# A change to a kernel

A Trainium2 kernel in Tile. Each change is traced through the code before it is run; then its result is given, and at the end why.

## The inputs

From the reference program:

~~~python
D_MODEL = 1024
BATCH = 1
SEQ = 512
DEPTH = 1
HEAD_DIM = 64
A_HEADS = 8
A_KV_HEADS = 2
B_HEADS = 8
B_KV_HEADS = 2
WINDOW = 128
BLOCK = 128
GRID_W = 64
ROPE_THETA = 10000.0
N_EXPERTS = 32
TOP_K = 4
D_FF = 1024
MOE_BLOCK = 128
SWIGLU_LIMIT = 7.0
SWIGLU_ALPHA = 1.702
LN_EPS = 1e-5
RMS_EPS = 1e-6
NEG_INF = -1e30
DN_ALPHA = (2.0 * DEPTH) ** 0.25
DN_BETA = (8.0 * DEPTH) ** -0.25
A_Q = A_HEADS * HEAD_DIM
A_KV = A_KV_HEADS * HEAD_DIM
B_Q = B_HEADS * HEAD_DIM
B_KV = B_KV_HEADS * HEAD_DIM
IN_SPLITS = (A_Q, A_KV, A_KV, B_Q, B_KV, B_KV, D_MODEL, D_MODEL)
IN_WIDTH = sum(IN_SPLITS)
IN_OFFSETS = tuple(int(o) for o in np.cumsum(IN_SPLITS)[:-1])
ALIBI_SLOPES = tuple(2.0 ** (-8.0 * (h + 1) / A_HEADS) for h in range(A_HEADS))
kernel_name = "hybrid_window_grid_attn_moe_deepnorm"
_drawn_inputs = setup_inputs
def setup_inputs(seed: int = 0) -> dict:
    key = jax.random.key(seed)
    ks = jax.random.split(key, 24)
    def nrm(k, shape, scale):
        return jax.random.normal(k, shape, jnp.float32) * scale
    col_scale = jnp.concatenate([
        jnp.ones((A_Q + A_KV,), jnp.float32), jnp.full((A_KV,), DN_BETA, jnp.float32),
        jnp.ones((B_Q + B_KV,), jnp.float32), jnp.full((B_KV,), DN_BETA, jnp.float32),
        jnp.ones((2 * D_MODEL,), jnp.float32)])
    return {
        "x": nrm(ks[0], (BATCH, SEQ, D_MODEL), 1.0),
        "ln0_g": 1.0 + nrm(ks[1], (D_MODEL,), 0.02),
        "ln0_b": nrm(ks[2], (D_MODEL,), 0.02),
        "w_in": nrm(ks[3], (DEPTH, D_MODEL, IN_WIDTH), D_MODEL ** -0.5) * col_scale,
        "a_sink": nrm(ks[4], (DEPTH, A_HEADS), 0.5),
        "b_q_norm": 1.0 + nrm(ks[5], (DEPTH, HEAD_DIM), 0.02),
        "b_k_norm": 1.0 + nrm(ks[6], (DEPTH, HEAD_DIM), 0.02),
        "w_branch_a": nrm(ks[7], (DEPTH, A_Q, D_MODEL), A_Q ** -0.5),
        "w_branch_b": nrm(ks[8], (DEPTH, B_Q, D_MODEL), B_Q ** -0.5),
        "w_out": nrm(ks[9], (DEPTH, D_MODEL, D_MODEL), D_MODEL ** -0.5 * DN_BETA),
        "ln1_g": 1.0 + nrm(ks[10], (DEPTH, D_MODEL), 0.02),
        "ln1_b": nrm(ks[11], (DEPTH, D_MODEL), 0.02),
        "w_router": nrm(ks[12], (DEPTH, D_MODEL, N_EXPERTS), D_MODEL ** -0.5),
        "b_router": nrm(ks[13], (DEPTH, N_EXPERTS), 0.01),
        "w_gate": nrm(ks[14], (DEPTH, N_EXPERTS, D_MODEL, D_FF), D_MODEL ** -0.5),
        "b_gate": nrm(ks[15], (DEPTH, N_EXPERTS, D_FF), 0.01),
        "w_up": nrm(ks[16], (DEPTH, N_EXPERTS, D_MODEL, D_FF), D_MODEL ** -0.5 * DN_BETA),
        "b_up": nrm(ks[17], (DEPTH, N_EXPERTS, D_FF), 0.01),
        "w_down": nrm(ks[18], (DEPTH, N_EXPERTS, D_FF, D_MODEL), D_FF ** -0.5 * DN_BETA),
        "b_down": nrm(ks[19], (DEPTH, N_EXPERTS, D_MODEL), 0.01),
        "ln2_g": 1.0 + nrm(ks[20], (DEPTH, D_MODEL), 0.02),
        "ln2_b": nrm(ks[21], (DEPTH, D_MODEL), 0.02),
    }
def setup_inputs(seed=0):
    import zlib
    import numpy as np
    out = dict(_drawn_inputs(seed))
    spreads = {}
    factors = {'a_sink': 26.327,
     'b_q_norm': 8.0,
     'b_k_norm': 8.0,
     'w_branch_b': 2.699,
     'b_router': 4.655,
     'b_gate': 27.399,
     'b_up': 33.217,
     'b_down': 8.0,
     'ln2_g': 8.728,
     'ln2_b': 8.124}
    for name, (base, spread) in spreads.items():
        noise = np.random.default_rng([zlib.crc32(name.encode()), seed]).standard_normal(out[name].shape)
        drawn = base * np.exp(spread * noise) if base else spread * noise
        out[name] = jnp.asarray(drawn.astype(out[name].dtype))
    for name, factor in factors.items():
        out[name] = (out[name] * factor).astype(out[name].dtype)
    return out
~~~

## The kernel

This version passes the check below. Parts that the changes do not touch are left out, as marked.

~~~python
import math
from contextlib import ExitStack
from itertools import chain
import concourse.bass as bass
import concourse.tile as tile
from concourse import mybir
from concourse._compat import with_exitstack
from concourse.bass import ds
F32 = mybir.dt.float32
F32R = mybir.dt.float32r
BF16 = mybir.dt.bfloat16
I32 = mybir.dt.int32
U32 = mybir.dt.uint32
AF = mybir.ActivationFunctionType
OP = mybir.AluOpType
AX = mybir.AxisListType
PSUM = bass.MemoryType.PSUM
DRAM = bass.MemoryType.DRAM
DM = 1024
T = 512
NT = T // 128
# ... lines 22 to 24 left out
NE = 32
# ... lines 26 to 34 left out
C_ID, C_IE, C_KB, C_RK, C_CAP, C_P, C_PM, C_IH, C_PH, C_KC, C_END = 0, 128, 160, 192, 224, 256, 257, 259, 260, 261, 262
SMALL = {e: e in (1, 27, 30, 31) or 2 <= e <= 24 and e % 2 == 0 for e in range(NE)} | {"o": False}
CAP = [64 if SMALL[e] else 128 for e in range(NE)]
class Stream:
# ... lines 39 to 46 left out
    def add(self, shape, load, halves):
# ... lines 48 to 62 left out
    def pump(self, at):
        self.load()
        while self.split < len(self.halves) and self.split <= min(at + self.look, self.limit):
# ... lines 66 to 76 left out
            self.low.tensor_tensor(l, src, h.bitcast(F32), op=OP.subtract)
# ... lines 78 to 94 left out
def hybrid_attention_moe(ctx: ExitStack, tc: tile.TileContext, x, ln0_g, ln0_b, w_in, a_sink, b_q_norm, b_k_norm,
# ... lines 96 to 116 left out
    ps = pool("ps", space=PSUM)
# ... lines 118 to 124 left out
    def split_to(h, l, src):
        nc.scalar.activation(h, src, AF.Copy)
        nc.vector.tensor_tensor(l, src, h.bitcast(F32), op=OP.subtract)
# ... lines 128 to 133 left out
    con = keep.tile([128, C_END], F32, name="con")
    ident = con[:, C_ID:C_ID + 128]
# ... lines 136 to 138 left out
    nc.sync.dma_start(con, consts)
# ... lines 140 to 143 left out
    nc.sync.dma_start(sink[:, 0], a_sink.to_broadcast([128, NH]))
    wi = w_in.rearrange("(k p) c -> p k c", p=128)
    def in_chunk(c0, mode):
# ... lines 147 to 152 left out
        return list(st.add((8, 256), load, halves))
# ... lines 154 to 160 left out
    for c in range(4):
# ... lines 162 to 165 left out
        h_br += st.add((8, 256), load, [(lambda r, i=i: r[:, 4 * i:4 * i + 4], hl((4, 256))) for i in range(2)])
    h_wo = []
    for c in range(4):
        v = w_out.rearrange("(k p) c -> p k c", p=128)[:, 2 * c:2 * c + 2]
        h_wo += st.add((2, DM), lambda raw, v=v: nc.sync.dma_start(raw, v),
# ... lines 171 to 179 left out
    def expert_chunks(w, e, ahead=False, behind=None):
        r = []
        for c in range(4):
            def load(raw, c=c):
                v = w[0, ds(expert_at(e), 1)]
                if SMALL[e]:
# ... lines 186 to 192 left out
            halves = [(lambda q, i=i: q[:, i:i + 1], None if SMALL[e] else hl((1, DM))) for i in range(2)]
            if behind is not None:
                r += st.use(behind + c, halves)
            else:
                r += st.add((2, DM), load, [] if ahead else halves)
        return r
    def load_gb(raw):
        for i, v in enumerate((ln2_g, ln2_b)):
            nc.sync.dma_start(raw[:, i], v.to_broadcast([128, DM]))
# ... lines 202 to 206 left out
    for e in range(NE + 1):
# ... lines 208 to 216 left out
        if e == NE - 1:
            before_y = len(st.chunks)
            h_g2 = st.add((2, DM), load_gb, [(lambda q: q, None)])[0]
            h_rank = {(r, q): st.add((2, DM), load_rank(r, q), [(lambda v: v, None)])[0]
                      for q in range(2) for r in range(4)}
    st.load()
    def rstd_of(r, var, s, eps):
# ... lines 224 to 227 left out
        nc.vector.tensor_scalar(v, var, s, eps, op0=OP.mult, op1=OP.add)
        nc.vector.reciprocal(r, v)
# ... lines 230 to 232 left out
        nc.vector.scalar_tensor_tensor(r, q, 1.5, r, op0=OP.add, op1=OP.mult)
# ... lines 234 to 250 left out
    def table(f):
        r = keep.tile([128, 1], F32, name="table", bufs=2)
        nc.scalar.activation(r, con[:, :1], f)
# ... lines 254 to 261 left out
    for i in range(2):
        for t, (r, nmr) in enumerate(stats):
            z = two(acc[:, t])[i]
            if t % 2:
                nc.vector.tensor_scalar(z, z, r, nmr, op0=OP.mult, op1=OP.add)
            else:
                nc.scalar.activation(z, z, AF.Identity, bias=nmr, scale=r)
    p = ps.tile([128, 32], F32, name="pp", bufs=2)
# ... lines 270 to 272 left out
    def h_turn(k):
        p = ps.tile([128, T], F32, name="s", bufs=3)
# ... lines 275 to 278 left out
        if k % 3 == 0:
            nc.vector.tensor_scalar(f, p, g, b, op0=OP.mult, op1=OP.add)
# ... lines 281 to 283 left out
        return lambda: nc.vector.tensor_tensor(hTL[:, k], f, hTH[:, k].bitcast(F32), op=OP.subtract)
    def proj_t(half, done):
        wh, wl = st.get(half)
        p = ps.tile([128, T], F32, name="pp", bufs=2)
# ... lines 288 to 293 left out
    def proj_k(halves, done, tag, bufs):
        p = [ps.tile([128, 2, 256], F32, name=tag, bufs=bufs) for _ in range(2)]
# ... lines 296 to 310 left out
    def key_stack(p, kk):
# ... lines 312 to 315 left out
        for g in range(2):
            a, b = halves64(g)
            nc.vector.tensor_tensor(kk[a, 2 + g], p[a], kk[a, g].bitcast(F32), op=OP.subtract)
            nc.vector.tensor_tensor(kk[b, 2 + g], p[a], kk[a, g].bitcast(F32), op=OP.subtract)
    def q_stack(p, q, h):
# ... lines 321 to 323 left out
        for g in range(2):
            a, b = halves64(g)
            nc.vector.tensor_tensor(q[b, h + g], p[a], q[a, h + g].bitcast(F32), op=OP.subtract)
    def att_scores(q, kk, pair, qb, banded, scale=None):
# ... lines 328 to 331 left out
        for i in range(2):
            h = 2 * pair + i
            s = ps.tile([128, T], F32, name="s", bufs=3)[:, :w]
# ... lines 335 to 338 left out
            if banded:
                c = (k0 - qb + 1) * 128
                nc.vector.tensor_tensor_reduce(e, s, bias[h][:, c:c + w], 1.0, sink[:, 1, h:h + 1], op0=OP.add,
                                               op1=OP.max, accum_out=mx[:, i:i + 1])
            else:
                nc.vector.reduce_max(mx[:, i:i + 1], s, AX.X)
# ... lines 345 to 352 left out
        if banded:
            es = hd.tile([128, 2], F32, name="es", bufs=3)
            nc.vector.tensor_tensor(es, sink[:, 0, 2 * pair:2 * pair + 2], nm, op=OP.add)
        sm = hd.tile([128, 2], F32, name="sm", bufs=3)
        for i in range(2):
            sc = SCALE if scale is None else scale[:, qb, 2 * pair + i:2 * pair + i + 1]
            nc.scalar.activation(P[i], S[i], AF.Exp, bias=nm[:, i:i + 1], scale=sc, accum_out=sm[:, i:i + 1])
        if banded:
            nc.scalar.activation(es, es, AF.Exp)
        return P, sm, es, k0, k1, g
    def att_divide(P, sm, es, *more):
        if es is not None:
            nc.vector.tensor_tensor(sm, sm, es, op=OP.add)
        nc.vector.reciprocal(sm, sm)
# ... lines 367 to 369 left out
    def att_turn(banded, P, k0, k1, g):
        PT = []
        for i, e in enumerate(P):
            p = ps.tile([128, NT, 128], F32, name="pt", bufs=2)
# ... lines 374 to 387 left out
    def attention(q, kk, v, oT, banded, prep=None, scale=None):
        units = [(qb, pair) for qb in range(NT) for pair in range(4)]
        S, U, po = {}, {}, None
        for n in range(len(units) + 2):
# ... lines 392 to 399 left out
            if n >= 2:
                ob, pair = units[n - 2]
                if pair == 0:
                    po = ps.tile([128, 4, 128], F32, name="o")
# ... lines 404 to 419 left out
    def v_turn(vt):
        p2 = ps.tile([128, NT, 128], F32, name="s", bufs=3)
# ... lines 422 to 424 left out
    pv = [ps.tile([128, T], F32, name="pt", bufs=2) for _ in range(2)]
# ... lines 426 to 451 left out
    table(AF.Exp)
# ... lines 453 to 459 left out
    for i in range(4):
        nc.gpsimd.dma_start(Y[i * T:(i + 1) * T].rearrange("(p r) d -> p (r d)", p=128),
                            zero[:, None].to_broadcast([128, 8, T]))
# ... lines 463 to 476 left out
    nc.gpsimd.dma_start(qkn[:, 0], b_q_norm.to_broadcast([128, HD]))
    nc.gpsimd.dma_start(qkn[:, 1], b_k_norm.to_broadcast([128, HD]))
# ... lines 479 to 481 left out
    for i in range(2):
        nc.vector.tensor_tensor(tab[i][:, :, 0], ropes[:, :, 0], qkn[:, i:i + 1].to_broadcast([128, NT, HD]), op=OP.mult)
# ... lines 484 to 492 left out
    def mean_square(dst, src):
# ... lines 494 to 496 left out
        nc.vector.reduce_sum(dst, d, AX.X)
    def rotate(eng, src, scale, i, t):
# ... lines 499 to 501 left out
        if scale is not None:
            eng.tensor_tensor(src, src, scale[:, :, None].to_broadcast(bc), op=OP.mult)
        for a in range(2):
            o, s_ = (v.rearrange("p n (h a d) -> p n h a d", a=2, d=16) for v in (u, src))
            w = tab[i][:, t, 1].rearrange("p (h a d) -> p h a d", a=2, d=16)[:, None, :, a]
            eng.tensor_tensor(o[:, :, :, a], s_[:, :, :, 1 - a], w.to_broadcast([128, n, 2, 16]), op=OP.mult)
        eng.tensor_tensor(src, src, tab[i][:, t, 0][:, None].to_broadcast(bc), op=OP.mult)
        eng.tensor_tensor(src, src, u, op=OP.add)
    sq = {}
    def q_done(c):
        def done(t, p):
# ... lines 513 to 517 left out
            if c:
                nc.vector.reduce_sum(rs[:, t, 0:8], sq[t].rearrange("p (n d) -> p n d", d=HD), AX.X)
        return done
    parts = {}
    def k_parts(t):
        d = parts["k", t] = hd.tile([128, 2, 2, 2, HD], F32R, name="kp", bufs=2)
        src = rk[:, t][:, :, None].to_broadcast([128, 2, 2, HD])
        nc.scalar.activation(d[:, :, 0], src, AF.Copy)
        nc.vector.tensor_tensor(d[:, :, 1], src, d[:, :, 0].bitcast(F32), op=OP.subtract)
    def k_turn(t):
        d = parts.pop(("k", t))
        p = ps.tile([128, 4, 128], F32R, name="pt", bufs=2)
# ... lines 530 to 533 left out
    def q_parts(t):
        parts[t] = []
        for i in range(2):
# ... lines 537 to 539 left out
            nc.vector.tensor_tensor(d[:, :, 1], r, d[:, :, 0].bitcast(F32), op=OP.subtract)
            parts[t].append(d)
    def q_turn(t):
        for i, d in enumerate(parts.pop(t)):
            p = ps.tile([128, 4, 128], F32R, name="pt", bufs=2)
# ... lines 545 to 576 left out
    table(AF.Exp)
# ... lines 578 to 606 left out
    for cc in range(4):
        for i, g in enumerate((gA, gB)):
            wh, wl = st.get(h_br[2 * cc + i])
            for c in (2 * cc, 2 * cc + 1):
                nc.scalar.activation(g[c], g[c], AF.Sigmoid)
                p = ps.tile([128, T], F32, name="s", bufs=3)
# ... lines 613 to 616 left out
        for c in (2 * cc, 2 * cc + 1):
            m = hd.tile([128, T], F32, name="f", bufs=2)
            nc.vector.tensor_tensor(m, gA[c], gB[c], op=OP.add)
            h, l = hd.tile([128, T], F32R, name=f"ga{c}"), hd.tile([128, T], F32R, name=f"gb{c}")
            nc.scalar.activation(h, m, AF.Copy, scale=1.0 / ALPHA)
            nc.vector.scalar_tensor_tensor(l, m, 1.0 / ALPHA, h.bitcast(F32), op0=OP.mult, op1=OP.subtract)
            M.append((h, l))
    for n, v in (("g1", ln1_g), ("b1", ln1_b)):
        for i in range(2):
            gv[n, i] = hd.tile([128, T], F32, name="P", bufs=4)
            nc.gpsimd.dma_start(gv[n, i], v[:, i * 512:i * 512 + 512].to_broadcast([128, 512]))
    wr = hd.tile([128, 2, KT, NE], F32, name="tab")
    nc.gpsimd.dma_start(wr[:, 0], w_router[0].rearrange("(k p) e -> p k e", p=128))
    nc.vector.tensor_tensor(wr[:, 1], wr[:, 0], cols[:, 2][:, :, None].to_broadcast([128, KT, NE]), op=OP.mult)
    cb = hd.tile([128, NE], F32, name="cb")
    nc.gpsimd.dma_start(cb, b_router.to_broadcast([128, NE]))
    p = ps.tile([128, NE], F32, name="o")
    for k in range(KT):
        nc.tensor.matmul(p, cols[:, 3, k:k + 1].to_broadcast([128, 128]), wr[:, 0, k], start=k == 0, stop=k == KT - 1)
    nc.vector.tensor_tensor(cb, p, cb, op=OP.add)
    iota_e = con[:, C_IE:C_IE + NE]
# ... lines 638 to 656 left out
    def z_turn(t):
        zt[t] = []
        for i in range(2):
            p = ps.tile([128, 4, 128], F32, name="pp", bufs=2)
# ... lines 661 to 664 left out
    def route(t):
        p = ps.tile([128, NE], F32, name="pp", bufs=2)
        for k in range(KT):
            nc.tensor.matmul(p, zt[t][k // 4][:, k % 4], wr[:, 1, k], start=k == 0, stop=k == KT - 1)
        nc.vector.tensor_tensor(lg[:, t], p, cb, op=OP.add)
        nc.vector.max(m8[:, t], lg[:, t])
        nc.vector.memset(m8[:, t, 4:], 3e38)
        nc.vector.match_replace(hot[:, t], m8[:, t], lg[:, t], -3e38)
        nc.vector.tensor_tensor(hotb[:, t], lg[:, t], hot[:, t], op=OP.not_equal)
    def affine(t):
        for i in range(2):
            a, eng = acc[:, t, i * 512:i * 512 + 512], nc.gpsimd
            eng.tensor_tensor(a, z[t][i], gv["g1", i], op=OP.mult)
            eng.tensor_tensor(a, a, gv["b1", i], op=OP.add)
        nc.gpsimd.dma_start(h1d[t * 128:t * 128 + 128], acc[:, t])
    def find(d, places, ts, eng, small=False):
        for t in ts:
            eng.tensor_scalar(d[:, t], cnt64 if small else cnt1, places[:, t:t + 1], None, op0=OP.is_equal)
    def places(t):
        p = ps.tile([128, NE], F32, name="pt", bufs=2)
        for u in range(t + 1):
            nc.tensor.matmul(p, tri if u == t else ones, hotb[:, u], start=u == 0, stop=u == t)
        nc.vector.scalar_tensor_tensor(posp[:, t], p, 1.0, hotb[:, t], op0=OP.add, op1=OP.mult)
        nc.vector.tensor_scalar(hot0[:, t], cnt1, posp[:, t, 0:1], None, op0=OP.is_equal)
# ... lines 689 to 692 left out
    oo = [[ps.tile([128, T], F32, name=n, bufs=b) for _ in range(2)] for n, b in (("pp", 2), ("pt", 2), ("s", 3))]
    oo.append([ps.tile([128, T], F32, name=n, bufs=b) for n, b in (("s", 3), ("o", 1))])
# ... lines 695 to 700 left out
    lg, hot = lh[:, 0], lh[:, 1]
    m8 = rp.tile([128, NT, 8], F32, name="m8")
    hotb = rp.tile([128, NT, NE], BF16, name="hotb")
    od = hd.tile([128, 2, 128], F32, name="PT", bufs=2)
    nc.gpsimd.dma_start(od, order)
    to = rp.tile([128, 2, 128], BF16, name="to")
# ... lines 707 to 712 left out
    posp = rp.tile([128, NT, NE], F32, name="posp")
    def hots_of(places, eng=nc.vector, n=0, pool=rp, small=False):
        d = pool.tile([128, NT, 128], BF16, name=f"hots{n % 2}")
        if places is not None:
            find(d, places, range(NT), eng, small)
        return d
    hots = {}
# ... lines 720 to 722 left out
    def selectors(turns, e0, e1):
        for h in range(2):
            nc.vector.tensor_scalar(es[:, h, e0:e1], turns[:, e0:e1], con[:, C_PM + h:C_PM + h + 1], None,
                                    op0=OP.is_equal)
    selectors(iota_e, 0, 1)
    raws = []
    for i in range(4):
        raws.append(hd.tile([128, T], F32, name=("u", "v", "f", "f")[i], bufs=(1, 1, 2, 2)[i])[:32])
        nc.gpsimd.dma_start(raws[i], (b_gate, b_up)[i // 2][0][:, i % 2 * T:i % 2 * T + T])
    def biases(i):
        if i > 1:
            nc.vector.tensor_scalar(raws[i], raws[i], 1.0, None, op0=OP.add)
        q = i % 2 * 64
        split_to(bgu[q:q + 32, i // 2], bgu[q + 32:q + 64, i // 2], raws[i])
    st.limit = h_wo[7]
    for k in range(4):
        w = st.get(h_wo[k])
        biases(k)
        for t in range(NT):
            mix(t, oo[t], k, w, False)
    wk = {k: st.get(h_wo[k]) for k in range(4, KT)}
    aux = rp.tile([128, NT, NE, 6], BF16, name="aux")
    for t in range(NT):
        nc.gpsimd.memset(aux[:, t, :, 0], 128.0 * t - BIG)
    nc.gpsimd.tensor_copy(aux[:, :, :, 1], con[:, C_P:C_P + 1][:, :, None].to_broadcast([128, NT, NE]))
    for t in range(NT):
        for k in range(4, KT):
            if k == 5 and t > 1:
                z_turn(t - 2)
                if t == 3:
                    places(0)
            if k == 7 and t > 1:
                route(t - 2)
            mix(t, oo[t], k, wk[k], k == KT - 1)
            if t == 3 and k < 6:
                st.limit = h_wo[7] + k - 3
                st.pump(st.limit)
        if t == 3:
            z_turn(2)
            places(1)
        norm(t, oo[t])
        if t < 3:
            affine(t)
    route(2)
    zp = [ps.tile([128, 4, 128], F32, name="s", bufs=3) for _ in range(2)]
    pick(0, True, False)
    pick(1, False, False)
    affine(3)
    z_turn(3)
    places(2)
    st.limit = h_wo[7] + 4
    st.pump(st.limit)
    route(3)
    pick(2, False, False)
    places(3)
    cnt = keep.tile([128, NE], F32, name="cnt")
    small = hd.tile([128, T], F32, name="u", bufs=1)
    key, kcol, cmp_, rk1 = small[:32, 0:32], small[:32, 32:33], small[:32, 64:96], small[:32, 96:97]
    atT = rp.tile([32, NE], F32, name="atT")
    def count(p):
        for t in range(NT):
            nc.tensor.matmul(p, ones, hotb[:, t], start=t == 0, stop=t == NT - 1)
        nc.vector.tensor_copy(cnt, p)
    p = ps.tile([128, NE + 1], F32, name="pt", bufs=2)
    for t in range(NT):
        nc.tensor.matmul(p[:, :NE], ones, hotb[:, t], start=t == 0, stop=False, skip_group_check=True)
    for t in range(NT):
        nc.tensor.matmul(p[:32, NE:], hotb[:, t], ones[:, :1], start=False, stop=t == NT - 1, skip_group_check=True)
    pick(3, False, True)
    nc.vector.scalar_tensor_tensor(key, p[:32, :NE], float(NE), con[:32, C_KB:C_KB + NE], op0=OP.mult, op1=OP.add)
    nc.vector.scalar_tensor_tensor(kcol, p[:32, NE:], float(NE), con[:32, C_KC:C_KC + 1], op0=OP.mult, op1=OP.add)
    nc.vector.tensor_scalar(cmp_, key, kcol, None, op0=OP.is_lt)
    nc.vector.reduce_sum(rk1, cmp_, AX.X)
    nc.vector.tensor_scalar(atT, con[:32, C_RK:C_RK + NE], rk1, None, op0=OP.is_equal)
    nc.vector.tensor_copy(cnt, p[:, :NE])
    pn = ps.tile([128, NE], F32, name="pp", bufs=2)
    nc.tensor.matmul(pn, con[:32, C_P:C_P + 1].to_broadcast([32, 128]), atT, start=True, stop=True)
    st.limit = 1 << 30
    close(hd)
    ax = pool("ax")
    mp = pool("mp")
    def turned(*names):
# ... lines 805 to 810 stand in the diff
    nc.vector.tensor_copy(turnI, pn[:1])
    nc.vector.tensor_copy(turns, pn)
    selectors(turns, 1, NE)
    st.known = before_y
    XT = {0: turned("xth", "xtl")}
    for k in range(KT):
        f = mp.tile([128, T], F32, name="rT")[:, k % 4 * 128:k % 4 * 128 + 128]
        g, b = (cols1[:, c, k:k + 1] for c in range(2))
        h, l = (d[:, k] for d in XT[0])
        nc.scalar.activation(h, zp[k // 4][:, k % 4], AF.Identity, bias=b, scale=g)
        nc.vector.tensor_scalar(f, zp[k // 4][:, k % 4], g, b, op0=OP.mult, op1=OP.add)
        nc.vector.tensor_tensor(l, f, h.bitcast(F32), op=OP.subtract)
    close(ps)
    ps = pool("pm", space=PSUM)
    def select(dst, n, hots, a, c0, c1):
        for t in range(NT):
            nc.tensor.matmul(dst, hots[:, t], a[:, t, c0:c1], start=t == 0, stop=t == NT - 1)
    def tokens_of(tok, p):
        nc.vector.scalar_tensor_tensor(tok, p[:, :, 0], BIG, p[:, :, 1], op0=OP.add, op1=OP.add)
    def weights_of(wgt, dest, p, tok, turns=("o",)):
        for i, e in enumerate(turns):
            nc.vector.scalar_tensor_tensor(dest[:, i:i + 1], p[:, i:i + 1, 5], float(2 * T if SMALL[e] else T),
                                           tok[:, i:i + 1], op0=OP.mult, op1=OP.add)
# ... lines 834 to 842 stand in the diff
        for i in range(n):
            select(p[:, i, :c], 1, hots[e0 + i], aux[:, :, e0 + i], 0, c)
        q = mp.tile([128, 2, 8], F32, name="picked", bufs=2)[:, :n, :c]
        nc.vector.tensor_copy(q, p[:, :n, :c])
        tokens_of(tokI[:, e0:e0 + n], q)
        for e in range(e0, e0 + n):
            if SMALL[e]:
                nc.vector.tensor_scalar(tokI[:, e:e + 1], tokI[:, e:e + 1], 2.0, con[:, C_IH:C_IH + 1], op0=OP.mult,
                                        op1=OP.add)
        weights_of(wgt[:, e0:e0 + n], dstI[:, e0:e0 + n], q, tokI[:, e0:e0 + n], range(e0, e0 + n))
    xg = mp.tile([128, DM], F32, name="xg0")
    nc.gpsimd.memset(xg, 0.0)
    def gather(x_, tok, small=False):
        src, n = (h1d[:].rearrange("r (h d) -> (r h) d", h=2), 2 * T) if small else (h1d[:], T)
        nc.gpsimd.indirect_dma_start(out=x_[:, :T] if small else x_, out_offset=None, in_=src,
                                     in_offset=bass.IndirectOffsetOnAxis(ap=tok, axis=0), bounds_check=n - 1,
                                     oob_is_err=False)
    def turn(h, l, src, i):
        p = ps.tile([128, 4, 128], F32, name="t", bufs=2)
        for j in range(4):
            nc.tensor.transpose(p[:, j], src[:, 4 * i + j::8], ident)
        split_to(h[:, 4 * i:4 * i + 4], l[:, 4 * i:4 * i + 4], p)
    st.slots(mp, 3)
    st.load()
    ew = keep.tile([128, NT, 2], F32, name="ew")
    R, RP = lh[:, 1], lh[:, 0]
    def by_expert(src, name):
        d = mp.tile([32, T], F32, name=name).rearrange("p (t c) -> p t c", t=NT)
        p = ps.tile([32, NT, 128], F32, name="t", bufs=2)
        for t in range(NT):
            nc.tensor.transpose(p[:, t], src[:, t], ident)
        nc.scalar.activation(d, p, AF.Copy)
        return d
    def by_turn(dst, src):
        p = ps.tile([128, NT, NE], F32, name="t", bufs=2)
# ... lines 878 to 892 stand in the diff
        nc.vector.tensor_copy(cnt64.rearrange("p (a b) -> p a b", a=2),
                              cnt1[:, None, :64].to_broadcast([128, 2, 64]))
    def weights_of_experts():
        rb["r"] = by_expert(R, "rT")
    def weights_by_turn():
        by_turn(RP, rb["r"])
    def parts_by_turn():
        tmp = mp.tile([128, 3, NT, NE], F32, name="y")
        tmp, a, b = tmp[:, 0], tmp[:, 1], tmp[:, 2]
        nc.vector.tensor_copy(a, hotb)
        for d in (1, 2, 4, 8, 16):
            nc.vector.tensor_copy(b[:, :, :d], a[:, :, :d])
            nc.vector.tensor_tensor(b[:, :, d:], a[:, :, d:], a[:, :, :NE - d], op=OP.add)
            a, b = b, a
        nc.vector.tensor_tensor(aux[:, :, :, 5], a, hotb, op=OP.subtract)
        nc.vector.tensor_copy(aux[:, :, :, 2], RP)
# ... lines 909 to 914 stand in the diff
        o = ps.tile([128, T], F32, name=f"{name}0")
        for j, half in enumerate(halves):
            for f in at.get(j, ()):
                f()
            w = st.get(half)
            if j == 0 and sel is not None:
                nc.tensor.matmul(o, sel, bgu[:, q], start=True, stop=False, skip_group_check=True)
            for i in range(2):
                nc.tensor.matmul(o[64 * i:64 * i + 64], xt(j), w[:, 0, i * 512:i * 512 + 512],
                                 start=j == 0 and sel is None, stop=j == 7, skip_group_check=True)
            st.done(half)
        return o
    def products(halves, xt, sel, q, name, at, get=None):
        o = [ps.tile([128, T], F32, name=f"{name}{i}") for i in range(2)]
        for j, half in enumerate(halves):
            for f in at.get(j, ()):
                f()
            wh, wl = (get or st.get)(half)
            for i in range(2):
                s = slice(i * 512, i * 512 + 512)
                if j == 0 and sel is not None:
                    nc.tensor.matmul(o[i], sel[i], bgu[:, q], start=True, stop=False)
                mm3(o[i], xt[0][:, j], xt[1][:, j], wh[:, 0, s], wl[:, 0, s], j == 0 and sel is None, j == 7)
        return o
    def silu(e):
        if SMALL[e]:
            G[e] = mp.tile([128, T], F32, name="sg")
            nc.scalar.activation(G[e], PG[e], AF.Silu, scale=GLU_A)
            return
        G[e] = mp.tile([128, DM], F32, name="sg")
        for i in range(2):
            nc.scalar.activation(G[e][:, i * 512:i * 512 + 512], PG[e][i], AF.Silu, scale=GLU_A)
    def act(e, i):
        s = slice(i * 512, i * 512 + 512)
        u = PU[e] if SMALL[e] else PU[e][i]
        nc.vector.tensor_scalar(u, u, -6.0, 8.0, op0=OP.max, op1=OP.min)
        nc.vector.scalar_tensor_tensor(G[e][:, s], G[e][:, s], GLU_MAX, u, op0=OP.min, op1=OP.mult)
    def result(o, w, to, dest):
        y = mp.tile([128, DM], F32, name="y")
        for i in range(2):
            nc.scalar.activation(y[:, i * 512:i * 512 + 512], o[i], AF.Copy, scale=w)
        nc.gpsimd.indirect_dma_start(out=to[:], out_offset=bass.IndirectOffsetOnAxis(ap=dest, axis=0), in_=y,
                                     in_offset=None, bounds_check=4 * T - 1, oob_is_err=False)
    def result64(o, w, dest):
        y = mp.tile([128, T], F32, name="y")
        nc.scalar.activation(y, o, AF.Copy, scale=w)
        nc.gpsimd.indirect_dma_start(out=Y[:].rearrange("r (h d) -> (r h) d", h=2),
                                     out_offset=bass.IndirectOffsetOnAxis(ap=dest, axis=0), in_=y,
                                     in_offset=None, bounds_check=8 * T - 1, oob_is_err=False)
    PG, PU, PD = {}, {}, {}
    def sel_of(e):
        if SMALL[e]:
            return sel64[e]
        return [es[:, q, e:e + 1].to_broadcast([128, 128]) for q in range(2)]
    sel64 = {}
    def turned64(d, src):
        p = ps.tile([128, 4, 128], F32, name="t", bufs=2)
        for b in range(4):
            nc.tensor.transpose(p[:, b], src[:, b:T:4], ident)
        nc.scalar.activation(d, p, AF.Copy)
        return lambda j: d[:, j % 4, j // 4 * 64:j // 4 * 64 + 64]
    def x_turn(e, i):
        if e < NE:
            if SMALL[e]:
                if i:
                    return
                sel64[e] = mp.tile([128, 128], F32R, name="bd" if e == 1 else "xtl")
                nc.scalar.activation(sel64[e].rearrange("p (a b) -> p a b", a=2),
                                     es[:, :, e:e + 1].to_broadcast([128, 2, 64]), AF.Copy)
                XT[e] = turned64(mp.tile([128, 4, 128], F32, name="y" if e == 1 else "xth"), xg)
                i = 1
            else:
                if i == 0:
                    XT[e] = turned("xth", "xtl")
                turn(*XT[e], xg, i)
            if i == 1 and e + 1 < NE:
                gather(xg, tokI[:, e + 1:e + 2], SMALL[e + 1])
    def a_turn(e, i):
        if SMALL[e]:
            if i == 0:
                AT[e] = turned64(mp.tile([128, 4, 128], F32, name="xth" if e == NE - 1 else "ath"), G[e])
            return
        if i == 0:
            AT[e] = turned("ath", "atl")
        turn(*AT[e], G[e], i)
    def r_turn():
        rb["b"] = mp.tile([32, DM], F32, name="bd")
        nc.gpsimd.dma_start(rb["b"], b_down[0])
    def base(t, i):
        p = ps.tile([128, T], F32, name="t", bufs=2)
        s = slice(i * 512, i * 512 + 512)
        nc.tensor.matmul(p, rb["r"][:, t], rb["b"][:, s], start=True, stop=True)
        nc.vector.scalar_tensor_tensor(acc[:, t, s], acc[:, t, s], ALPHA, p, op0=OP.mult, op1=OP.add)
    def add_rank(r, t, src):
        nc.gpsimd.dma_start(acc[:, t], src[r * T + t * 128:r * T + t * 128 + 128], accum_op=OP.add)
    def add_chunk(r, q):
        v = st.get(h_rank[r, q])
        for t in (2 * q, 2 * q + 1):
            nc.vector.tensor_tensor(acc[:, t], acc[:, t], v[:, t % 2], op=OP.add)
        st.done(h_rank[r, q])
    lastT, lastY, lastP = {}, {}, {}
    def last_turn(e):
        if not lastT:
            d = mp.tile([128, 2, NT, 128], F32, name="bd")
            lastT.update({i: d[:, i] for i in range(2)})
        p = ps.tile([128, NT, 128], F32, name="t", bufs=2)
        for t in range(NT):
            nc.tensor.transpose(p[:, t], posp[:, t, e:e + 1].to_broadcast([128, 128]), ident)
        nc.vector.tensor_scalar(lastT[e % 2], p, con[:, C_PH:C_PH + 1], None, op0=OP.is_equal)
    def last_result(e):
        lastY[e] = mp.tile([128, T], F32, name="y" if e % 2 else "sg")
        nc.scalar.activation(lastY[e], PD[e], AF.Copy, scale=wgt[:, e:e + 1])
    def last_acc(t, part=range(2)):
        for i in part:
            n, b = ((("u0", 1), ("u1", 1)), (("d1", 1), ("g1", 1)), (("t", 2), ("t", 2)), (("g0", 1), ("d0", 1)))[t][i]
            lastP[t, i] = ps.tile([128, T], F32, name=n, bufs=b)
            nc.tensor.matmul(lastP[t, i], ident, two(acc[:, t])[i], start=True, stop=False, skip_group_check=True)
    def last_add(e, t, part=range(2)):
        for i in part:
            s = slice(64 * i, 64 * i + 64)
            nc.tensor.matmul(lastP[t, i], lastT[e % 2][s, t], lastY[e][s], start=False, stop=e == NE - 1,
                             skip_group_check=True)
    eb = ax.tile([128, 3, NB + 1], F32, name="eb")
    ct = ax.tile([1, 1 + NB], I32, name="ct")
    def blocks():
        nov = mp.tile([128, T], F32, name="rT")[:, :4 * NE].rearrange("p (a b) -> p a b", a=4)
        x = nov[:, 3]
        nc.vector.tensor_tensor(x, cnt, con[:, C_CAP:C_CAP + NE], op=OP.subtract)
        nc.vector.tensor_scalar(nov[:, 0], x, 0.0, None, op0=OP.is_gt)
        for c in (128.0, 256.0, 384.0):
            nc.vector.scalar_tensor_tensor(nov[:, 0], x, c, nov[:, 0], op0=OP.is_gt, op1=OP.add)
        a, b = nov[:, 1], nov[:, 2]
        nc.vector.tensor_copy(a, nov[:, 0])
        for d in (1, 2, 4, 8, 16):
            nc.vector.tensor_copy(b[:, :d], a[:, :d])
            nc.vector.tensor_tensor(b[:, d:], a[:, d:], a[:, :NE - d], op=OP.add)
            a, b = b, a
        nc.vector.tensor_tensor(b, a, nov[:, 0], op=OP.subtract)
        nc.vector.scalar_tensor_tensor(b, b, 128.0, con[:, C_CAP:C_CAP + NE], op0=OP.mult, op1=OP.subtract)
        blk = mp.tile([128, DM], F32, name="bd")[:, :NB * NE].rearrange("p (a b) -> p a b", b=NE)
        of = mp.tile([128, DM], F32, name="y")[:, :NB * NE].rearrange("p (a b) -> p a b", b=NE)
        bc = [128, NB, NE]
        num = iota_e[:, :NB, None]
        nc.vector.tensor_tensor(blk, a[:, None].to_broadcast(bc), num.to_broadcast(bc), op=OP.is_le)
        nc.vector.reduce_sum(eb[:, 0, :NB, None], blk, AX.X)
        nc.vector.tensor_tensor(blk, eb[:, 0, :NB, None].to_broadcast(bc), iota_e[:, None].to_broadcast(bc),
                                op=OP.is_equal)
        nc.vector.tensor_tensor(of, blk, b[:, None].to_broadcast(bc), op=OP.mult)
        nc.vector.reduce_sum(eb[:, 1, :NB, None], of, AX.X)
        nc.vector.scalar_tensor_tensor(eb[:, 1, :NB], iota_e[:, :NB], 128.0, eb[:, 1, :NB], op0=OP.mult,
                                       op1=OP.subtract)
        nc.vector.tensor_tensor(of, blk, turns[:, None].to_broadcast(bc), op=OP.mult)
        nc.vector.reduce_sum(eb[:, 2, :NB, None], of, AX.X)
        nc.vector.tensor_copy(ct[:, 0:1], a[:1, NE - 1:NE])
        nc.vector.tensor_copy(ct[:, 1:], eb[:1, 2, :NB])
    def kind(e):
        return products64 if SMALL[e] else products
    def gates_of(e, at):
        PG[e] = kind(e)(HG[e], XT[e], sel_of(e), 0, "g", at)
    def ups_of(e, at):
        at[0] = [lambda: silu(e)]
        PU[e] = kind(e)(HU[e], XT[e], sel_of(e), 1, "u", at)
# ... lines 1077 to 1093 stand in the diff
                at[2] = [lambda: start(f + 3, n)]
                at[4] = [lambda: choose(f + 3, n)]
            if f == 3:
                at[1] = [r_turn]
            if 4 <= f < 8:
                at[3] = [lambda: base(f - 4, 0)]
                at[5] = [lambda: base(f - 4, 1)]
            ups_of(f, at)
            at = {5: [lambda: x_turn(e + 2, 0)], 6: [lambda: x_turn(e + 2, 1)]}
            if e == NE - 3:
                at[2] = [lambda: last_turn(f)]
            if e == NE - 2:
                at = {2: [lambda: a_turn(f, 0)], 4: [lambda: last_turn(f)]}
        else:
            at = {6: [lambda: table(AF.Sqrt)]}
        PD[e] = kind(e)(HD_[e], AT[e], None, None, "d", at)
        if e >= NE - 2:
            last_result(e)
        elif SMALL[e]:
            result64(PD[e], wgt[:, e:e + 1], dstI[:, e:e + 1])
        else:
            result(PD[e], wgt[:, e:e + 1], Y, dstI[:, e:e + 1])
        if e == NE - 3:
            st.known = 1 << 30
            st.load()
        if e == NE - 2:
            gb = st.get(h_g2)
            for q in range(2):
                for r in range(4):
                    add_chunk(r, q)
                for t in (2 * q, 2 * q + 1):
                    part = range(2 if t < 3 else 1)
                    last_acc(t, part)
                    last_add(e, t, part)
    def slot(dtype):
        p, tag = st.free.pop(0)
        return p.tile([128, 2, DM], dtype, name=tag, bufs=1)
    st.free = [f for f in st.free if f[0] is not mp]
    res = [f[:, i] for f in (slot(F32), slot(F32)) for i in range(2)]
    def ln2_norm(ts, of):
        for t, (r, nmr) in zip(ts, ln_scale(row_stats([of(t) for t in ts]))):
            for a, z in zip(of(t), two(res[t])):
                nc.scalar.activation(z, a, AF.Identity, bias=nmr, scale=r)
    def ln2_affine(t):
        for i in range(2):
            nc.vector.tensor_tensor(two(res[t])[i], two(res[t])[i], two(gb[:, 0])[i], op=OP.mult)
            eng = nc.vector if 2 * t + i > 4 else nc.gpsimd
            eng.tensor_tensor(two(res[t])[i], two(res[t])[i], two(gb[:, 1])[i], op=OP.add)
        nc.sync.dma_start(out[t * 128:t * 128 + 128], res[t])
    for t in range(NT):
        if t == 3:
            last_acc(t, [1])
            last_add(NE - 2, t, [1])
        last_add(NE - 1, t)
    for t in (0, 2):
        ln2_norm((t, t + 1), lambda t: [lastP[t, i] for i in range(2)])
    for t in range(NT):
        ln2_affine(t)
    n_over = nc.values_load(ct[:1, 0:1], min_val=0, max_val=NB)
    with tc.If(n_over > 0):
        for t in range(NT):
            for i in range(2):
                nc.vector.tensor_copy(two(acc[:, t])[i], lastP[t, i])
    close(ps, mp)
    with tc.If(n_over > 0):
        mp, ps = pool("lp"), pool("lps", space=PSUM)
        Y2 = dram.tile([4 * T, DM], F32, name="Y2")
        zero = mp.tile([128, DM], F32, name="y")
        nc.vector.memset(zero, 0.0)
        for i in range(16):
            nc.gpsimd.dma_start(Y2[i * 128:i * 128 + 128], zero)
        xg = mp.tile([128, DM], F32, name="xg0")
        nc.gpsimd.memset(xg, 0.0)
        with tc.For_i(0, n_over, 1) as i:
            eng = [mybir.EngineType.SP]
            e = nc.values_load(ct[:1, ds(i + 1, 1)], engines=eng, min_val=0, max_val=NE - 1)
            col = mp.tile([128, 3], F32, name="col")
            for j in range(3):
                nc.vector.tensor_copy(col[:, j:j + 1], eb[:, j, ds(i, 1)])
            oh = mp.tile([128, NE], F32, name="oh")
            nc.vector.tensor_scalar(oh, iota_e, col[:, 0:1], None, op0=OP.is_equal)
            pe = mp.tile([128, NT, NE], F32, name="pe")
            nc.vector.tensor_tensor(pe, posp, oh[:, None].to_broadcast([128, NT, NE]), op=OP.mult)
            pl = mp.tile([128, NT], F32, name="pl")
            nc.vector.reduce_sum(pl[:, :, None], pe, AX.X)
            nc.vector.tensor_scalar(pl, pl, col[:, 1:2], None, op0=OP.subtract)
            ae = mp.tile([128, NT, 6, NE], F32, name="ae")
            nc.vector.tensor_tensor(ae, aux.rearrange("p t e c -> p t c e"),
                                    oh[:, None, None].to_broadcast([128, NT, 6, NE]), op=OP.mult)
            a8 = mp.tile([128, NT, 6], F32, name="a8")
            nc.vector.reduce_sum(a8[:, :, :, None], ae, AX.X)
            ab = mp.tile([128, NT, 6], BF16, name="ab")
            nc.vector.tensor_copy(ab, a8)
            p = ps.tile([128, 1, 6], F32, name="t", bufs=2)
            select(p[:, 0], 1, hots_of(pl, pool=mp), ab, 0, 6)
            q = mp.tile([128, 1, 6], F32, name="picked")
            nc.vector.tensor_copy(q, p)
            ti, di = (mp.tile([128, 1], I32, name=f"i{j}") for j in range(2))
            w1 = mp.tile([128, 1], F32, name="w1")
            tokens_of(ti, q)
            weights_of(w1, di, q, ti)
            gather(xg, ti)
            sel = mp.tile([128, 2], F32R, name="sel")
            nc.vector.tensor_tensor(sel, con[:, C_PM:C_PM + 2], col[:, 2:3].to_broadcast([128, 2]), op=OP.is_equal)
            def fetch(w):
                def get(j):
                    raw = mp.tile([128, DM], F32, name="raw", bufs=3)
# ... lines 1201 to 1206 left out
            for j in range(2):
                turn(*xt, xg, j)
            sb = [sel[:, q:q + 1].to_broadcast([128, 128]) for q in range(2)]
# ... lines 1210 to 1214 left out
            for j in range(2):
                a_turn("o", j)
# ... lines 1217 to 1224 left out
        close(ps, mp)
_INS = ["x", "ln0_g", "ln0_b", "w_in", "a_sink", "b_q_norm", "b_k_norm", "w_branch_a", "w_branch_b", "w_out", "ln1_g",
        "ln1_b", "w_router", "b_router", "w_gate", "b_gate", "w_up", "b_up", "w_down", "b_down", "ln2_g", "ln2_b"]
def _tables():
# ... lines 1229 to 1239 left out
    c[:, C_IH] = i // 64
# ... lines 1241 to 1244 left out
    turns = [e for e in range(1, NE) if SMALL[e]] + [e for e in range(1, NE) if not SMALL[e]] + [0]
# ... lines 1246 to 1269 left out
~~~

## The check

Each version is built for the chip and then run in the instruction-level simulator with its race detector on. The run must end, and the outputs must be finite and agree with the reference within bounds. A version can fail by a data race, a semaphore race, a deadlock, NaN or inf, wrong values, a read of memory that it has not written, or a refusal by the build. The simulator fills memory that was never written with NaN and refuses most reads of bytes that still belong to an earlier tile. Tile gives a tile its slot at its first write; tiles of one tag take their slots in the order in which the code first writes them, while other ready work may be reordered; a deadlock over slots is found when the kernel is built.

## Change 1, to the kernel above

~~~diff
--- before.py
+++ after.py
@@ -805,6 +805,7 @@
         return [mp.tile([128, 8, 128], F32R, name=n) for n in names]
     tokI = ax.tile([128, NE], I32, name="tokI")
     dstI = ax.tile([128, NE], I32, name="dstI")
+    tok1 = ax.tile([128, 1], I32, name="tok1")
     wgt = ax.tile([128, NE], F32, name="wgt")
     turnI = ax.tile([1, NE], I32, name="turnI")
     turns = ax.tile([128, NE], F32, name="turns")
@@ -834,9 +835,17 @@
         nc.vector.tensor_scalar(wgt, p[:, :, 2], 1.0 / GLU_A, None, op0=OP.mult)
         for j in (3, 4):
             nc.vector.scalar_tensor_tensor(wgt, p[:, :, j], 1.0 / GLU_A, wgt, op0=OP.mult, op1=OP.add)
-    def start(e0, n):
+    def start(e0, n, eng=None):
         for e in range(e0, e0 + n):
-            hots[e] = hots_of(posp[:, :, e], nc.gpsimd, e, small=SMALL[e])
+            hots[e] = hots_of(posp[:, :, e], eng or nc.gpsimd, e, small=SMALL[e])
+    def first_tokens():
+        p = ps.tile([128, 1, 2], F32, name="t", bufs=2)
+        select(p[:, 0], 1, hots[1], aux[:, :, 1], 0, 2)
+        q = mp.tile([128, 2, 8], F32, name="picked", bufs=2)[:, :1, :2]
+        nc.vector.tensor_copy(q, p)
+        tokens_of(tok1, q)
+        nc.vector.tensor_scalar(tok1, tok1, 2.0, con[:, C_IH:C_IH + 1], op0=OP.mult, op1=OP.add)
+        gather(xg, tok1, True)
     def choose(e0, n):
         c = 6
         p = ps.tile([128, 2, 8], F32, name="t", bufs=2)
@@ -878,15 +887,16 @@
         for t in range(NT):
             nc.tensor.matmul(p[:, t], src[:, t], atT, start=True, stop=True)
         nc.vector.tensor_copy(dst, p)
-    nc.vector.tensor_tensor(R, lg, m8[:, :, 0:1].to_broadcast([128, NT, NE]), op=OP.subtract)
-    nc.scalar.activation(R, R, AF.Exp)
-    nc.vector.tensor_tensor(R, R, hotb, op=OP.mult)
-    nc.vector.reduce_sum(ew[:, :, 0:1], R, AX.X)
-    nc.vector.reciprocal(ew[:, :, 1:2], ew[:, :, 0:1])
-    nc.vector.tensor_tensor(R, R, ew[:, :, 1:2].to_broadcast([128, NT, NE]), op=OP.mult)
     rb = {}
     def places_of_experts():
         rb["p"] = by_expert(posp, "rT")
+    def weights():
+        nc.vector.tensor_tensor(R, lg, m8[:, :, 0:1].to_broadcast([128, NT, NE]), op=OP.subtract)
+        nc.scalar.activation(R, R, AF.Exp)
+        nc.vector.tensor_tensor(R, R, hotb, op=OP.mult)
+        nc.vector.reduce_sum(ew[:, :, 0:1], R, AX.X)
+        nc.vector.reciprocal(ew[:, :, 1:2], ew[:, :, 0:1])
+        nc.vector.tensor_tensor(R, R, ew[:, :, 1:2].to_broadcast([128, NT, NE]), op=OP.mult)
     def places_by_turn():
         by_turn(posp, rb.pop("p"))
         nc.vector.tensor_scalar(hotb, posp, 0.0, None, op0=OP.is_gt)
@@ -909,6 +919,7 @@
         nc.vector.tensor_tensor(tmp, RP, aux[:, :, :, 2], op=OP.subtract)
         nc.vector.tensor_copy(aux[:, :, :, 3], tmp)
         nc.vector.tensor_tensor(aux[:, :, :, 4], tmp, aux[:, :, :, 3], op=OP.subtract)
+    def turns_counted():
         count(ps.tile([128, NE], F32, name="t", bufs=2))
     AT, G, U = {}, {}, {}
     def products64(halves, xt, sel, q, name, at):
@@ -1077,17 +1088,13 @@
         act(e, 0)
         if not SMALL[e]:
             act(e, 1)
-    def first_rows():
-        choose(0, 2)
-        gather(xg, tokI[:, 1:2], SMALL[1])
-        start(2, 1)
-    gates_of(0, {1: [places_of_experts], 2: [places_by_turn, weights_of_experts, lambda: start(0, 2)],
-                 3: [weights_by_turn], 4: [parts_by_turn], 6: [first_rows]})
-    ups_of(0, {1: [lambda: choose(2, 1)], 2: [lambda: start(3, 2)], 4: [lambda: choose(3, 2)], 6: [lambda: x_turn(1, 0)]})
+    gates_of(0, {1: [places_of_experts, weights], 4: [places_by_turn, lambda: start(1, 1, nc.vector), weights_of_experts],
+                 5: [first_tokens, lambda: start(2, 1)], 6: [weights_by_turn], 7: [parts_by_turn]})
+    ups_of(0, {2: [turns_counted], 4: [lambda: choose(1, 2), lambda: start(3, 2)], 6: [lambda: x_turn(1, 0)]})
     for e in range(NE):
         f = e + 1
         if f < NE:
-            gates_of(f, {1: [blocks] if f == 10 else [], 5: [lambda: a_turn(e, 0)], 6: [lambda: a_turn(e, 1)]})
+            gates_of(f, {1: [blocks] if f == 10 else [lambda: choose(3, 2)] if f == 1 else [], 5: [lambda: a_turn(e, 0)], 6: [lambda: a_turn(e, 1)]})
             at = {}
             n = min(2, NE - 3 - f)
             if f % 2 == 0 and n > 0:
~~~

### Trace

1. The diff, hunk by hunk.
 - Hunk 1: new tile `tok1`, [128,1] I32, in pool `ax`.
 - Hunk 2: `start` gains an engine argument. New `first_tokens` uses PSUM tag "t" (bufs 2), SBUF tag "picked" (bufs 2), `hots[1]`, `aux[:, :, 1]` columns 0 to 1, `tok1` and `xg`.
 - Hunk 3: the six lines that turn `R` into weights move into `weights()`.
 - Hunk 4: the `count(...)` call leaves `parts_by_turn` for `turns_counted`.
 - Hunk 5: `first_rows` goes, and with it `choose(0, 2)` and the gather through `tokI[:, 1:2]`. The schedule of expert 0's gate and up products is rewritten. `choose(3, 2)` moves into `gates_of(1, ...)`.

2. Are the operands of `first_tokens` legal? `p` is fp32 [128,1,2] in PSUM. `select(p[:, 0], 1, hots[1], aux[:, :, 1], 0, 2)` issues four bf16 matmuls, t = 0..3, start at 0 and stop at 3, all into one bank. `nc.vector.tensor_copy(q, p)` reads PSUM on VectorE, which the Trainium skill's PSUM page allows, into q of [128,1,2]. `tokens_of(tok1, q)` has [128,1] operands. The int32 `tensor_scalar` has the same form as the one in `choose`. Index values stay near 1024, below the 2^24 up to which the VectorE page calls integers exact. Legal.

3. Is everything `first_tokens` reads written first? `aux[..., 0]` and `aux[..., 1]` come from `nc.gpsimd.memset` and `nc.gpsimd.tensor_copy`, much earlier. `hots[1]` comes from `start(1, 1, nc.vector)` at j=4, after `places_by_turn` in the same list has rewritten `posp` by turn. The position tables match: SMALL[1] is true, so `cnt64` is used, and it is filled at the end of `places_by_turn`, before that start. `gather(xg, tok1, True)` follows the zeroing of `xg`. The token arithmetic 2·token + `C_IH` equals what `choose` gives a small expert. This closes.

4. Does moving the weights break a reuse? `R = lh[:, 1]` and `RP = lh[:, 0]`, while `lg, hot = lh[:, 0], lh[:, 1]`. At j=1, `weights` reads `lg`, `m8` and the by-expert `hotb`. The overwrite of `hotb` is in `places_by_turn` at j=4, and that of `lg` through `RP` is in `weights_by_turn` at j=6. At j=4, `rb.pop("p")` is read before `by_expert(R, "rT")` takes the single "rT" slot. Both orders are program order on tracked tiles, so `R` is complete at j=4. No fault.

5. `parts_by_turn` at j=7 needs `RP` (j=6) and by-turn `hotb` (j=4). `turns_counted` in the up product at j=2 reads by-turn `hotb`, and `blocks`, the next reader of `cnt`, comes at f=10. Closed.

6. Do the `hots` slots cycle? Names are `hots{n % 2}`, one slot each in `rp` as far as printed. Experts 1 and 2 take hots1 and hots0 at gate j=4 and j=5. `choose(1, 2)` reads both at up j=4, and the next entry, `start(3, 2)`, retakes hots1 then hots0. `choose(3, 2)` at gate j=1 of f=1 reads those. At f=2, `start(5, 2)` retakes them and `choose(5, 2)` reads them. Every retake follows the last read in code, so no slot cycle appears. The "t" PSUM tiles of the prologue are each copied out right away.

7. Are `tokI` columns written before each gather? `x_turn(1, 0)` at up j=6 turns the rows fetched by `tok1`, then gathers with `tokI[:, 2:3]`, written by `choose(1, 2)` at up j=4. `x_turn(2, 0)`, inside expert 0's down product, gathers with `tokI[:, 3:4]`, written by `choose(3, 2)` in `gates_of(1)`, which precedes that product. These close.

8. Which experts does `choose` now cover? It writes `tokI`, `dstI` and `wgt` at columns e0 to e0+n-1. Prologue: `choose(1, 2)` gives 1 and 2. Gate of f=1: `choose(3, 2)` gives 3 and 4. In the loop, f=2 with n=2 gives 5 and 6; the middle trip f=14 gives 17 and 18; f=26 gives 29 and 30; f=28 with n=min(2, 1)=1 gives 31; f=30 has n=-1 and gives none. The union is 1..31. Column 0 was in the removed `choose(0, 2)`.

9. Does anything still read column 0? On trip e=0, SMALL[0] is false (0 is outside the tuple and below 2), so the loop reaches `result(PD[e], wgt[:, e:e + 1], Y, dstI[:, e:e + 1])`. Inside, `nc.scalar.activation(..., AF.Copy, scale=w)` reads `wgt[:, 0:1]` as a pointer scale for both halves, and the indirect DMA takes row offsets from `dstI[:, 0:1]`. Expert 0's input avoids `tokI` (`XT[0]` comes from `zp`), but its weight and destinations do not.

10. Could another line write column 0? `weights_of` is called in `choose` and, in the overflow loop, on `w1` and `di`. `first_tokens` writes only `tok1`. The hunk holds old lines 1077 to 1093 without a gap, as do the hunks around `start` and `choose`. Earlier left-out lines precede the creation of `wgt` and `dstI`. No writer remains.

11. What are those bytes? `ax` opens right after `close(hd)`, so `wgt` and `dstI` can lie where `hd` tiles lay. Column 0 is then either bytes still belonging to an earlier tile, whose read the simulator refuses, or never-written memory filled with NaN. `bounds_check` with `oob_is_err=False` guards row offsets only, and does nothing for the ScalarE read of `wgt[:, 0:1]`, which precedes the scatter.

12. Weighing. The unwritten column is read on every schedule, at the first expert's result. NaN in `y`, or rows of expert 0 missing from `Y`, would be later consequences of the same read. No race, slot cycle or illegal operand was found in the rest. The forecast is a failure at the read of `wgt[:, 0:1]` or `dstI[:, 0:1]`, which nothing has written.

Verdict before the run: it reads memory that it has not written, or goes out of bounds (chance of passing: 3 in 100).

### Result

The version read memory that it had not written, or went out of bounds.

~~~text
RuntimeError: Attempt to read data for sbuf tensor wgt_3881 (id: 564) accessed memory that's potentially conflicting with
  - kp_3798 (line 663, id: 553)
~~~

## Trying a fix

Steps 8 to 11 already found this fault. The message's `wgt_3881` is the `wgt` of step 9, whose unwritten column 0 still holds bytes of `kp_3798`, the earlier `hd` tile. A repair can start and choose expert 0 before `result` on trip 0, after `hots0` is free again.

~~~diff
--- before.py
+++ after.py
@@ -1095,5 +1095,7 @@
         f = e + 1
         if f < NE:
-            gates_of(f, {1: [blocks] if f == 10 else [lambda: choose(3, 2)] if f == 1 else [], 5: [lambda: a_turn(e, 0)], 6: [lambda: a_turn(e, 1)]})
+            gates_of(f, {1: [blocks] if f == 10 else [lambda: choose(3, 2)] if f == 1 else [],
+                         2: [lambda: start(0, 1)] if f == 1 else [], 4: [lambda: choose(0, 1)] if f == 1 else [],
+                         5: [lambda: a_turn(e, 0)], 6: [lambda: a_turn(e, 1)]})
             at = {}
             n = min(2, NE - 3 - f)
~~~

`choose(0, 1)` writes column 0 of `tokI`, `dstI` and `wgt` in the gate product of f=1, before the result of expert 0. `start(0, 1)` takes `hots0` after `choose(3, 2)` has read it and before `start(5, 2)` retakes it; `aux` and `posp` are by turn and complete. The "t" and "picked" tiles are copied out at once, so no slot cycle is expected. What remains is a fault in the rescheduled prologue that the first message hid. Chance of passing: 88 in 100.

The patched version passed the check.

The run confirms that `wgt` and the rest of the tables are now readable before use and that the values agree; the patched version was not run on a chip. The patch cures the fault: column 0 gets its own selection, with the change's new prologue left whole. It gives up no part of the change, but places one more `start` and `choose` in expert 1's gate product. No hunk was tested alone. The printed code shows no further column to mend.

## Why change 1 failed

The deciding rule is the checker's: it refuses most reads of bytes that still belong to an earlier tile. The missing writer comes from the code. Before the change, `choose(0, 2)` in `first_rows` protected these lines by filling columns 0 and 1. The message names no instruction; the scale read in `result` is likely the one.

A chip would be harmed too (not run): stale bytes would stand as expert 0's weights and destinations, and `bounds_check` drops the rows whose offsets are past the limit.

The trace in hindsight. The forecast was right. Step 8 decided it, by listing the columns 1 to 31 that `choose` covers; steps 9 and 10 added the reader and the absent writer. The patched version passed once column 0 had its writer, so no second fault lay behind the first in this check.

Step 2 rests on a guess: "Index values stay near 1024". Real small-expert indices reach 2·511+1 = 1023, but an empty column of `hots` yields `BIG` before the doubling, and `BIG` is not printed.

Step 11 left two cases open, an earlier tile's bytes or unwritten NaN. The message settles it for the first.

To carry over. When a prologue is rescheduled and one call that filled several columns is split or replaced, list the columns that each remaining call writes and compare them with every reader, including late ones such as the result scale and scatter offsets of the first item.
